# Windowed sink attention and gated linear attention, merged, with layer normalisation

A Trainium2 kernel in Tile, and a series of changes to it. Each change is traced through the code, then its result is given.

The kernel walks 2112 tokens in six chunks for windowed attention, then for two pairs of linear-attention heads, then in twelve passes of 352 columns for the gated merge, and last for the output projection with layer normalisation. Each projection by `proj` or `proj_t` runs on the tensor engine as three matmuls per block of 128 rows over hi and lo halves, and ScalarE and VectorE evacuate the result from PSUM tag `pd`; attention and state work uses tag `pa`. Attention and state work is queued in `side` and called by `tick()` between projections. Intermediate results pass through the DRAM tiles `gl_d`, `ua_d`, `ug_d` and `mg_d`. Dependencies tracked per tile order the engines, the tensor engine keeps code order, and tags `u`, `w` and `x` recycle their slots once all accessors of an old tile are done.

## The inputs

The reference program's inputs, by name, type and shape:

~~~text
x_prompt: float32 [1, 2048, 1024]
x_sample: float32 [8, 8, 1024]
cache_k: float32 [1, 8, 128, 2, 64]
cache_v: float32 [1, 8, 128, 2, 64]
state_gla: float32 [1, 8, 4, 128, 256]
rel_bias_table: float32 [32, 8]
w_in: float32 [1, 1024, 6416]
w_gk_up: float32 [1, 16, 512]
b_gk: float32 [1, 512]
attn_sink: float32 [1, 8]
gla_norm_w: float32 [1, 256]
w_pa: float32 [1, 512, 1024]
w_pg: float32 [1, 1024, 1024]
w_o: float32 [1, 1024, 1024]
ln_g: float32 [1, 1024]
ln_b: float32 [1, 1024]
~~~

## The kernel

This version passes the check below.

~~~python
import math
from collections import deque
from contextlib import ExitStack
import numpy as np
import concourse.bass as bass
import concourse.tile as tile
from concourse import mybir
from concourse.masks import make_identity
from concourse._compat import with_exitstack
F32 = mybir.dt.float32
F32R = mybir.dt.float32r
U32 = mybir.dt.uint32
AF = mybir.ActivationFunctionType
ALU = mybir.AluOpType
AX = mybir.AxisListType
PSUM = bass.MemoryType.PSUM
DRAM = bass.MemoryType.DRAM
P = 128
D = 1024
NP = 2048
NB = 8
TS = 8
NS = NB * TS
NT = NP + NS
NH = 8
G = 4
HD = 64
W = 128
KT = D // P
EPS = 1e-5
ALPHA = 2.0 ** 0.25
NEG = -1e30
GH = 4
HK = 128
HV = 256
CH = 64
CHUNKS = [(0, 384), (384, 384), (768, 384), (1152, 384), (1536, 256), (1792, 320)]
TM = 384
MCH = 352
LB = 384
NU = 30
NX = 20
NW = 70
@with_exitstack
def kernel_body(ctx, tc, io):
    nc = tc.nc
    mm = nc.tensor.matmul
    const = ctx.enter_context(tc.tile_pool(name="const", bufs=1))
    sb = ctx.enter_context(tc.tile_pool(name="sb", bufs=1))
    psd = ctx.enter_context(tc.tile_pool(name="psd", bufs=3, space=PSUM))
    psa = ctx.enter_context(tc.tile_pool(name="psa", bufs=5, space=PSUM))
    dram = ctx.enter_context(tc.tile_pool(name="dram", bufs=1, space=DRAM))
    ctx.enter_context(tc.manual_schedule(engines={mybir.EngineType.PE}))
    def pd():
        return psd.tile([P, 512], F32, tag="pd", name="pd")
    def pa():
        return psa.tile([P, 512], F32, tag="pa", name="pa")
    def wtile(dt=F32, name="w"):
        return sb.tile([P, D], dt, tag="w", name=name, bufs=28)
    def unit(dt=F32, name="u"):
        return sb.tile([P, TM], dt, tag="u", name=name, bufs=NU)
    def small(shape, name, bufs=3):
        return sb.tile(shape, F32, tag=name, name=name, bufs=bufs)
    ua_d = dram.tile([P, 4, NT], F32, name="ua_d")
    ug_d = dram.tile([P, 8, NT], F32, name="ug_d")
    mg_d = dram.tile([P, 8, NT], F32, name="mg_d")
    gl_d = dram.tile([32, NT], F32, name="gl_d")
    bs_d = dram.tile([NH, P, LB], F32, name="bs_d")
    side = deque()
    def at(d, fn):
        while len(side) <= d:
            side.append([])
        side[d].append(fn)
    def tick():
        if side:
            for fn in side.popleft():
                fn()
    def drain():
        while side:
            tick()
    def split(dst_h, dst_l, src):
        nc.scalar.copy(dst_h, src)
        nc.vector.tensor_tensor(dst_l, src, dst_h.bitcast(F32), ALU.subtract)
    wseq = [0, 10]
    wready = deque()
    def wload(n=1):
        for _ in range(n):
            i = wseq[0]
            if i >= wseq[1]:
                return
            wseq[0] += 1
            st = sb.tile([P, D], F32, tag="wst", name="wst", bufs=2)
            nc.sync.dma_start(st, io["wt"][i])
            hi = wtile(F32R, "wh")
            lo = wtile(F32R, "wl")
            split(hi, lo, st)
            wready.append((hi, lo))
    def wget():
        if not wready:
            wload()
        return wready.popleft()
    def load_split(src, k, t0, T, new):
        st = sb.tile([P, TM], F32, tag="xst", name="xst", bufs=3)
        nc.sync.dma_start(st[:, :T], src[:, k, t0:t0 + T])
        hi, lo = new(), new()
        split(hi[:, :T], lo[:, :T], st[:, :T])
        return hi, lo
    def load_x(src, t0, T):
        new = lambda: sb.tile([P, TM], F32R, tag="x", name="x", bufs=NX)
        return [load_split(src, k, t0, T, new) for k in range(KT)]
    def proj(ps, w, x, T, off=0):
        hi, lo = w
        n = len(x)
        for k in range(n):
            s = slice((off + k) * P, (off + k + 1) * P)
            xh, xl = x[k]
            mm(ps, hi[:, s], xh[:, :T], start=(k == 0), stop=False)
            mm(ps, hi[:, s], xl[:, :T], start=False, stop=False)
            mm(ps, lo[:, s], xh[:, :T], start=False, stop=(k == n - 1))
    def proj_t(ps, x, c0, n, w, N):
        per = D // N
        for k in range(KT):
            hi, lo = w[k // per]
            r = slice((k % per) * N, (k % per + 1) * N)
            xh, xl = x[k]
            xs = slice(c0, c0 + n)
            mm(ps, xh[:, xs], hi[:, r], start=(k == 0), stop=False)
            mm(ps, xl[:, xs], hi[:, r], start=False, stop=False)
            mm(ps, xh[:, xs], lo[:, r], start=False, stop=(k == KT - 1))
    def gate(dst, ps, T):
        th = unit(name="th")
        nc.scalar.activation(th[:, :T], ps, AF.Tanh, scale=0.5)
        nc.vector.scalar_tensor_tensor(dst[:, :T], th[:, :T], 1.0, ps, ALU.add, ALU.mult)
    wload()
    x = load_x(io["xT"], *CHUNKS[0])
    wload(2)
    ident = const.tile([P, P], F32, name="ident")
    make_identity(nc, ident)
    cmask = const.tile([P, P], F32, name="cmask")
    smask = const.tile([NS, NS], F32, name="smask")
    bsel = const.tile([NS, NB], F32, name="bsel")
    rmask = const.tile([P, TM], F32, name="rmask")
    smaskr = const.tile([P, NS], F32, name="smaskr")
    nw_h = const.tile([P, 2], F32, name="nw_h")
    mhalf = const.tile([P, 1], F32, name="mhalf")
    a_per = [const.tile([P, P], F32, name=f"aper{i}") for i in range(4)]
    as_per = const.tile([NS, NS], F32, name="asper")
    wgs = const.tile([P, KT, 32], F32R, name="wgs")
    wg = unit(name="wg")
    nc.gpsimd.dma_start(wg[:, :KT * 16].rearrange("p (k r) -> p k r", r=16), io["w_glr"])
    wgv = wg[:, :KT * 16].rearrange("p (k r) -> p k r", r=16)
    nc.scalar.copy(wgs[:, :, 0:16], wgv)
    nc.vector.tensor_tensor(wgs[:, :, 16:32], wgv, wgs[:, :, 0:16].bitcast(F32), ALU.subtract)
    for t, n in ((cmask, "c_causal"), (smask, "c_scausal"), (bsel, "c_bsel"), (rmask, "c_reset"),
                 (smaskr, "c_sreset"), (nw_h, "norm_w")):
        nc.gpsimd.dma_start(t, io[n])
    nc.vector.tensor_scalar(nw_h, nw_h, 0.5, None, op0=ALU.mult)
    nc.gpsimd.memset(mhalf, -0.5)
    for t in a_per + [as_per]:
        nc.gpsimd.memset(t, 0.0)
    sink = const.tile([P, NH], F32, name="sink")
    nsink = const.tile([P, NH], F32, name="nsink")
    sink_s = const.tile([P, 2], F32, name="sink_s")
    nsink_s = const.tile([P, 2], F32, name="nsink_s")
    st1 = {}
    def setup1():
        oneh, wneg, brow = unit(name="oneh"), unit(name="wneg"), unit(name="brow")
        rtab = small([32, NH], "rtab", 1)
        nc.gpsimd.dma_start(oneh[:32, :LB], io["c_onehot"])
        nc.gpsimd.dma_start(rtab, io["rel"])
        nc.gpsimd.dma_start(wneg[:NH, :LB], io["c_win"])
        nc.gpsimd.dma_start(sink, io["sink"].broadcast_to([P, NH]))
        ssel = unit(name="ssel")[:NH, :2 * P].rearrange("h (a p) -> h a p", a=2)
        scol = small([NH, 1], "scol", 1)
        nc.gpsimd.dma_start(ssel, io["c_ssel"])
        nc.gpsimd.dma_start(scol, io["sink"].rearrange("a h -> h a"))
        bps = pa()
        mm(bps[:NH, :LB], rtab, oneh[:32, :LB], start=True, stop=True)
        nc.vector.tensor_tensor(brow[:NH, :LB], bps[:NH, :LB], wneg[:NH, :LB], ALU.add)
        nc.gpsimd.dma_start(bs_d, brow[:NH, :LB].unsqueeze(1).broadcast_to([NH, P, LB]))
        sps = pa()
        for kv in range(2):
            mm(sps[:, kv:kv + 1], ssel[:, kv, :], scol, start=True, stop=True)
        nc.vector.tensor_copy(sink_s, sps[:, :2])
        nc.vector.tensor_scalar(nsink_s, sink_s, -1.0, None, op0=ALU.mult)
        nc.vector.tensor_scalar(nsink, sink, -1.0, None, op0=ALU.mult)
    def setup2():
        flat = bs_d.rearrange("h q j -> h (q j)")
        for kv in range(2):
            b = wtile(name="bias").rearrange("p (g k) -> p g k", g=G)
            for g in range(G):
                f = flat[kv * G + g, 127:127 + P * (LB - 1)].rearrange("(q j) -> q j", j=LB - 1)
                nc.gpsimd.dma_start(b[:, g, :], f[:, :2 * W])
            st1["bias", kv] = b
    def setup3():
        flat = bs_d.rearrange("h q j -> h (q j)")
        bias_s = unit(name="bias_s")[:, :2 * (W + TS)].rearrange("p (a k) -> p a k", a=2)
        for b in range(4):
            for h in range(NH):
                r = 32 * b + 8 * (h % G)
                f = flat[h, 127:127 + TS * (LB - 1)].rearrange("(q j) -> q j", j=LB - 1)
                nc.gpsimd.dma_start(bias_s[r:r + TS, h // G, :], f[:, :W + TS])
        st1["bias_s"] = bias_s
    def att_scores(A, bi, kv):
        pr = slice(kv * HD, (kv + 1) * HD)
        first = A["kprev"] is None and bi == 0
        k0 = W if first else 0
        kT = A["kT"]
        s = wtile(name="s").rearrange("p (g k) -> p g k", g=G)
        bias = st1["bias", kv]
        for g in range(0, G, 2):
            ps = pa().rearrange("p (a k) -> p a k", a=2)
            for j in range(2):
                q = A["q"][g + j][pr, bi * W:(bi + 1) * W]
                if bi > 0:
                    mm(ps[:, j, :], q, kT[pr, (bi - 1) * W:(bi + 1) * W], start=True, stop=True)
                else:
                    if not first:
                        kp, Tq = A["kprev"]
                        mm(ps[:, j, :W], q, kp[pr, Tq - W:Tq], start=True, stop=True)
                    mm(ps[:, j, W:], q, kT[pr, :W], start=True, stop=True)
            nc.vector.tensor_tensor(s[:, g:g + 2, k0:], ps[:, :, k0:], bias[:, g:g + 2, k0:], ALU.add)
        hs = slice(kv * G, (kv + 1) * G)
        nm, sm, es, rd = (small([P, G], n) for n in ("nm", "sm", "es", "rd"))
        nc.vector.tensor_reduce(nm, s[:, :, k0:], AX.X, ALU.max, negate=True)
        nc.vector.tensor_tensor(nm, nm, nsink[:, hs], ALU.min)
        for g in range(G):
            nc.scalar.activation(s[:, g, k0:], s[:, g, k0:], AF.Exp, bias=nm[:, g:g + 1], accum_out=sm[:, g:g + 1])
        nc.vector.tensor_tensor(es, sink[:, hs], nm, ALU.add)
        nc.scalar.activation(es, es, AF.Exp)
        nc.vector.tensor_tensor(es, es, sm, ALU.add)
        nc.vector.reciprocal(rd, es)
        for g in range(G):
            nc.vector.tensor_scalar(s[:, g, k0:], s[:, g, k0:], rd[:, g:g + 1], None, op0=ALU.mult)
        A["s", bi, kv] = s
    def att_trans(A, bi, kv):
        first = A["kprev"] is None and bi == 0
        s = A.pop(("s", bi, kv))
        pT = wtile(name="pT").rearrange("p (a q) -> p a q", a=2)
        for hf in range(1 if first else 0, 2):
            tp = pa()
            for g in range(G):
                nc.tensor.transpose(tp[:, g * P:(g + 1) * P], s[:, g, hf * W:(hf + 1) * W], ident)
            if hf:
                nc.vector.tensor_copy(pT[:, hf], tp)
            else:
                nc.scalar.copy(pT[:, hf], tp)
        A["pT", bi, kv] = pT
    def att_out(A, bi):
        first = A["kprev"] is None and bi == 0
        ot = pa()
        h0 = 1 if first else 0
        for hf in range(h0, 2):
            vb = A["vt"][:, bi] if hf else (A["vt"][:, bi - 1] if bi > 0 else A["vprev"])
            for kv in range(2):
                pr = slice(kv * HD, (kv + 1) * HD)
                mm(ot[pr, :], vb[:, pr], A["pT", bi, kv][:, hf], start=(hf == h0), stop=(hf == 1))
        for g in range(G):
            sl = A["sil"][g][:, bi * W:(bi + 1) * W]
            nc.vector.scalar_tensor_tensor(sl, ot[:, g * P:(g + 1) * P], 0.5, sl, ALU.mult, ALU.mult)
    def att_store(A, t0, T):
        for g in range(G):
            nc.sync.dma_start(ua_d[:, g, t0:t0 + T], A["sil"][g][:, :T])
    def samp_prep(A, Tp):
        sk = io["ck"].rearrange("b w c -> w b c")
        sv = io["cv"].rearrange("b w c -> w b c")
        kc = wtile(name="kc").rearrange("p (b c) -> p b c", b=NB)
        vc = wtile(name="vc").rearrange("p (b c) -> p b c", b=NB)
        nc.sync.dma_start(kc, sk)
        nc.sync.dma_start(vc, sv)
        nc.gpsimd.dma_start(io["o_ks"][:, 0:W - TS, :], io["ck"][:, TS:W, :])
        nc.gpsimd.dma_start(io["o_vs"][:, 0:W - TS, :], io["cv"][:, TS:W, :])
        kcT = wtile(name="kcT").rearrange("p (b c) -> p b c", b=NB)
        for b0 in range(0, NB, 4):
            tp = pa()
            for b in range(4):
                nc.tensor.transpose(tp[:, b * P:(b + 1) * P], kc[:, b0 + b, :], ident)
            nc.scalar.copy(kcT[:, b0:b0 + 4, :].rearrange("p b c -> p (b c)"), tp)
        A["kcT"], A["vc"] = kcT, vc
    def samp_rows(A, Tp):
        rows = unit(name="rows")
        tp = pa()
        for j, (src, dst) in enumerate(((A["kT"], io["o_ks"]), (A["vT"], io["o_vs"]))):
            nc.tensor.transpose(tp[:NS, j * P:(j + 1) * P], src[:, Tp:Tp + NS], ident)
        nc.tensor.transpose(tp[:, 2 * P:3 * P], A["kT"][:, Tp - W:Tp], ident)
        nc.vector.tensor_copy(rows[:NS, :2 * P], tp[:NS, :2 * P])
        nc.vector.tensor_copy(rows[:, 2 * P:], tp[:, 2 * P:3 * P])
        for j, dst in enumerate((io["o_ks"], io["o_vs"])):
            for b in range(NB):
                nc.gpsimd.dma_start(dst[b, W - TS:W, :], rows[b * TS:(b + 1) * TS, j * P:(j + 1) * P])
        nc.gpsimd.dma_start(io["o_kp"], rows[:, 2 * P:3 * P])
        nc.gpsimd.dma_start(io["o_vp"], A["vt"][:, Tp // W - 1])
        vn = wtile(name="vn").rearrange("p (b c) -> p b c", b=NB)[:TS]
        for b0 in range(0, NB, 4):
            tp = pa()
            for b in range(4):
                nc.tensor.transpose(tp[:TS, b * P:(b + 1) * P],
                                    A["vT"][:, Tp + (b0 + b) * TS:Tp + (b0 + b + 1) * TS], ident)
            nc.scalar.copy(vn[:, b0:b0 + 4, :].rearrange("p b c -> p (b c)"), tp[:TS, :])
        A["vn"] = vn
    def samp_scores(A, Tp, kv):
        NK = W + TS
        pr = slice(kv * HD, (kv + 1) * HD)
        if kv == 0:
            qs = unit(name="qs")[:, :NB * G * TS].rearrange("p (b g t) -> p b g t", g=G, t=TS)
            for g in range(G):
                nc.vector.tensor_copy(qs[:, :, g, :],
                                      A["q"][g][:, Tp:Tp + NS].rearrange("p (b t) -> p b t", t=TS))
            A["qs"] = qs
        qs = A["qs"]
        ss = unit(name="ss")[:, :2 * NK].rearrange("p (a k) -> p a k", a=2)
        for bg in range(2):
            sp = pa()
            for b4 in range(4):
                b = bg * 4 + b4
                lq = qs[pr, b, :, :].rearrange("p g t -> p (g t)")
                o = sp[32 * b4:32 * b4 + 32, :]
                tpos = (kv * HD, 32 * b4)
                mm(o[:, :W], lq, A["kcT"][pr, b, :], start=True, stop=True, tile_position=tpos)
                mm(o[:, W:NK], lq, A["kT"][pr, Tp + b * TS:Tp + (b + 1) * TS], start=True, stop=True,
                   tile_position=tpos)
            nc.vector.tensor_tensor(ss[:, bg, :], sp[:, :NK], st1["bias_s"][:, kv, :], ALU.add)
        nm, sm, e, rd = (small([P, 2], n) for n in ("nm", "sm", "es", "rd"))
        nc.vector.tensor_reduce(nm, ss, AX.X, ALU.max, negate=True)
        nc.vector.tensor_tensor(nm, nm, nsink_s[:, kv:kv + 1].broadcast_to([P, 2]), ALU.min)
        for bg in range(2):
            nc.scalar.activation(ss[:, bg, :], ss[:, bg, :], AF.Exp, bias=nm[:, bg:bg + 1],
                                 accum_out=sm[:, bg:bg + 1])
        nc.scalar.activation(e, nm, AF.Exp, bias=sink_s[:, kv:kv + 1])
        nc.vector.tensor_tensor(e, e, sm, ALU.add)
        nc.vector.reciprocal(rd, e)
        for bg in range(2):
            nc.vector.tensor_scalar(ss[:, bg, :], ss[:, bg, :], rd[:, bg:bg + 1], None, op0=ALU.mult)
        A["ss", kv] = ss
    def samp_trans(A, kv):
        NK = W + TS
        ss = A["ss", kv]
        tp = pa()
        for bg in range(2):
            nc.tensor.transpose(tp[:, bg * P:(bg + 1) * P], ss[:, bg, :W], ident)
            nc.tensor.transpose(tp[:TS, 256 + bg * P:256 + (bg + 1) * P], ss[:, bg, W:NK], ident)
        p12 = wtile(name="p12")
        nc.scalar.copy(p12[:, :256], tp[:, :256])
        nc.vector.tensor_copy(p12[:TS, 256:512], tp[:TS, 256:])
        A["p12", kv] = p12
    def samp_out(A, Tp):
        ot = pa()
        otv = ot.rearrange("p (b r) -> p b r", r=32)
        for b in range(NB):
            for kv in range(2):
                pr = slice(kv * HD, (kv + 1) * HD)
                p12 = A["p12", kv]
                mm(otv[pr, b, :], A["vc"][:, b, pr], p12[:, b * 32:(b + 1) * 32], start=True, stop=False)
                mm(otv[pr, b, :], A["vn"][:, b, pr], p12[:TS, 256 + b * 32:256 + (b + 1) * 32], start=False, stop=True)
        for g in range(G):
            sl = A["sil"][g][:, Tp:Tp + NS].rearrange("p (b t) -> p b t", t=TS)
            nc.vector.scalar_tensor_tensor(sl, otv[:, 0:NB, g * TS:(g + 1) * TS], 0.5, sl, ALU.mult, ALU.mult)
    def wcap(n):
        wseq[1] = n
    W1 = {}
    kprev = vprev = None
    for c, (t0, T) in enumerate(CHUNKS):
        last = c == len(CHUNKS) - 1
        Tp = T - (NS if last else 0)
        nblk = Tp // W
        if last:
            wcap(16)
        A = {"kprev": kprev, "vprev": vprev, "q": [], "sil": []}
        def wt1(key):
            if c == 0:
                W1[key] = wget()
                wload()
            return W1[key]
        def step(ps_use, w=None):
            if w is not None:
                ps = pd()
                proj(ps[:, :T], w, x, T)
                ps_use(ps[:, :T])
            if last:
                wload()
            tick()
        kT = unit(name="kT")
        step(lambda ps: nc.scalar.copy(kT[:, :T], ps), wt1("k"))
        A["kT"] = kT
        vT = unit(name="vT")
        vt = unit(name="vt").rearrange("p (b c) -> p b c", b=3)
        A["vT"], A["vt"] = vT, vt
        def vtrans(vT=vT, vt=vt, nblk=nblk):
            tp = pa()
            for i in range(nblk):
                nc.tensor.transpose(tp[:, i * P:(i + 1) * P], vT[:, i * P:(i + 1) * P], ident)
            nc.vector.tensor_copy(vt[:, :nblk].rearrange("p b c -> p (b c)"), tp[:, :nblk * P])
        step(lambda ps: nc.scalar.copy(vT[:, :T], ps), wt1("v"))
        at(1, vtrans)
        if c == 0:
            at(1, setup1)
            at(2, setup2)
            at(4, setup3)
        for g in range(G):
            qT = unit(name="qT")
            A["q"].append(qT)
            step(lambda ps: nc.scalar.mul(qT[:, :T], ps, HD ** -0.5), wt1(("q", g)))
        lag = 2 if c == 0 else 0
        for bi in range(nblk):
            o = lag + 1 + 3 * bi
            at(o, lambda A=A, bi=bi: att_scores(A, bi, 0))
            at(o + 1, lambda A=A, bi=bi: att_scores(A, bi, 1))
            at(o + 3, lambda A=A, bi=bi: att_trans(A, bi, 0))
            at(o + 4, lambda A=A, bi=bi: att_trans(A, bi, 1))
            at(o + 5, lambda A=A, bi=bi: att_out(A, bi))
        o = lag + 1 + 3 * (nblk - 1) + 5
        if last:
            at(0, lambda A=A, Tp=Tp: samp_rows(A, Tp))
            at(o - 3, lambda A=A, Tp=Tp: samp_prep(A, Tp))
            at(o - 1, lambda A=A, Tp=Tp: samp_scores(A, Tp, 0))
            at(o, lambda A=A, Tp=Tp: samp_scores(A, Tp, 1))
            at(o + 2, lambda A=A, Tp=Tp: (samp_trans(A, 0), samp_trans(A, 1)))
            at(o + 3, lambda A=A, Tp=Tp: samp_out(A, Tp))
            o += 3
        at(o, lambda A=A, t0=t0, T=T: att_store(A, t0, T))
        gl = unit(name="gl")
        ps = pd()
        for k in range(KT):
            mm(ps[:32, :T], wgs[:, k, :], x[k][0][:, :T], start=(k == 0), stop=False)
            mm(ps[:32, :T], wgs[:, k, :], x[k][1][:, :T], start=False, stop=(k == KT - 1))
        nc.scalar.copy(gl[:32, :T], ps[:32, :T])
        nc.sync.dma_start(gl_d[:, t0:t0 + T], gl[:32, :T])
        tick()
        for g in range(G):
            sil = unit(name="sil")
            A["sil"].append(sil)
            w = wt1(("ga", g))
            if g == G - 1:
                xn = load_x(io["xT"], *CHUNKS[(c + 1) % len(CHUNKS)])
            step(lambda ps: gate(sil, ps, T), w)
        x = xn
        kprev, vprev = (kT, T), vt[:, nblk - 1]
    R = {}
    def rings():
        R["Sb"] = wtile(name="Sb").rearrange("p (a v) -> p a v", a=4)
        ring = wtile(name="ring")
        R["on"] = [ring[:, i * HV:(i + 1) * HV] for i in range(2)]
        R["kT"] = [ring[:, 512 + i * P:512 + (i + 1) * P] for i in range(4)]
        R["a"] = a_per
    def samp_ring():
        qk = wtile(name="qk")
        R["qz"] = qk[:, :512].rearrange("p (b t) -> p b t", b=NB)
        R["kz"] = qk[:NS, 512:].rearrange("p (b k) -> p b k", b=4)
        nc.gpsimd.memset(R["qz"], 0.0)
    cnt = {"a": 0, "on": 0, "kT": 0}
    def rot(key):
        r = R[key][cnt[key] % len(R[key])]
        cnt[key] += 1
        return r
    sstate = {}
    def gla_z(B):
        c, j, T, Tp, nt, last = B["c"], B["j"], B["T"], B["Tp"], B["nt"], B["last"]
        nch = Tp // CH
        ps = pd()
        mm(ps[:, :T], B["wgk"][:, j * HK:(j + 1) * HK], B["g33"][:33, :T], start=True, stop=True)
        a, b = unit(name="ga"), unit(name="gb")
        nc.scalar.activation(a[:, :T], ps[:, :T], AF.Abs)
        nc.scalar.activation(a[:, :T], a[:, :T], AF.Exp, scale=-1.0)
        nc.scalar.activation(a[:, :T], a[:, :T], AF.Ln, bias=1.0)
        nc.vector.scalar_tensor_tensor(a[:, :T], ps[:, :T], 0.0, a[:, :T], ALU.min, ALU.subtract)
        nc.vector.tensor_tensor_scan(b[:, :Tp], rmask[:, :Tp], a[:, :Tp], 0.0, ALU.mult, ALU.add)
        if last:
            nc.vector.tensor_tensor_scan(b[:, Tp:T], smaskr, a[:, Tp:T], 0.0, ALU.mult, ALU.add)
        eb, en, ek = unit(name="eb"), unit(name="en"), unit(name="ek")
        for (o, n, L) in ([(0, nch, CH)] + ([(Tp, NB, TS)] if last else [])):
            bv = b[:, o:o + n * L].rearrange("p (c l) -> p c l", l=L)
            nc.vector.tensor_tensor(ek[:, o:o + n * L].rearrange("p (c l) -> p c l", l=L),
                                    bv[:, :, L - 1:L].broadcast_to([P, n, L]), bv, ALU.subtract)
        nc.scalar.activation(en[:, :T], b[:, :T], AF.Exp, scale=-1.0 / 16)
        nc.scalar.activation(ek[:, :T], ek[:, :T], AF.Exp, scale=1.0 / 16)
        nc.scalar.activation(eb[:, :T], b[:, :T], AF.Exp, scale=1.0 / 16)
        ebl = eb[:, :Tp].rearrange("p (i c l) -> p i c l", c=2, l=CH)
        m1, m2, e01 = small([P, 3, 2], "m1"), small([P, 3, 2], "m2"), small([P, 3], "e01")
        nc.gpsimd.memset(m1[:, :, 0:1], 1.0)
        nc.gpsimd.memset(m2[:, :, 1:2], 1.0)
        nc.vector.tensor_copy(m1[:, :nt, 1:2], ebl[:, :, 0, CH - 1:CH])
        nc.vector.tensor_copy(m2[:, :nt, 0:1], ebl[:, :, 1, CH - 1:CH])
        nc.vector.tensor_tensor(e01[:, :nt].unsqueeze(2), m1[:, :nt, 1:2], m2[:, :nt, 0:1], ALU.mult)
        if last:
            e8 = small([P, NB], "e8", 2)
            nc.vector.tensor_copy(e8.unsqueeze(2), eb[:, Tp:T].rearrange("p (c l) -> p c l", l=TS)[:, :, TS - 1:TS])
            B["e8"] = e8
        B.update(qt=eb, kt=en, kd=ek, m1=m1, m2=m2, e01=e01)
    def gla_k(B, ps):
        T, Tp, nt = B["T"], B["Tp"], B["nt"]
        nc.vector.tensor_tensor(B["kt"][:, :T], ps, B["kt"][:, :T], ALU.mult)
        nc.vector.tensor_tensor(B["kd"][:, :T], ps, B["kd"][:, :T], ALU.mult)
        k2 = unit(name="k2")
        v = lambda t: t[:, :Tp].rearrange("p (c l) -> p c l", l=CH)
        nc.vector.tensor_tensor(
            v(k2), v(B["kd"]),
            B["m2"][:, :nt].rearrange("p i c -> p (i c)").unsqueeze(2).broadcast_to([P, 2 * nt, CH]), ALU.mult)
        B["k2"] = k2
    def gla_q(B, ps):
        T, Tp, nt = B["T"], B["Tp"], B["nt"]
        nc.vector.scalar_tensor_tensor(B["qt"][:, :T], ps, HK ** -0.5, B["qt"][:, :T], ALU.mult, ALU.mult)
        qi = unit(name="qi")
        v = lambda t: t[:, :Tp].rearrange("p (c l) -> p c l", l=CH)
        nc.vector.tensor_tensor(
            v(qi), v(B["qt"]),
            B["m1"][:, :nt].rearrange("p i c -> p (i c)").unsqueeze(2).broadcast_to([P, 2 * nt, CH]), ALU.mult)
        B["qi"] = qi
    def gla_a(B, i):
        ts = slice(i * P, (i + 1) * P)
        c0 = slice(i * P, i * P + CH)
        c1 = slice(i * P + CH, (i + 1) * P)
        ap = pa()
        mm(ap[:, :P], B["kt"][:, ts], B["qt"][:, ts], start=True, stop=True)
        mm(ap[:CH, P:P + CH], B["kd"][:, c0], B["qt"][:, c1], start=True, stop=True)
        nc.tensor.transpose(ap[:, 256:256 + P], B["k2"][:, ts], ident)
        A_ = rot("a")
        nc.vector.copy_predicated(A_, cmask.bitcast(U32), ap[:, :P])
        nc.scalar.copy(A_[:CH, CH:], ap[:CH, P:P + CH])
        kT2 = rot("kT")
        nc.scalar.copy(kT2, ap[:, 256:256 + P])
        B["a", i] = (A_, kT2)
    def gla_norm(B, key, o, n):
        on = rot("on")
        sq = small([P, 1], "sq")
        nc.scalar.activation(on[:n], o, AF.Square, scale=1.0 / 16, accum_out=sq[:n])
        nc.gpsimd.tensor_scalar(sq[:n], sq[:n], EPS, None, op0=ALU.add)
        nc.gpsimd.tensor_tensor(sq[:n], sq[:n], mhalf[:n], ALU.pow)
        nc.scalar.mul(on[:n], o, sq[:n])
        B["on", key] = on
    def gla_b(B, i):
        j = B["j"]
        ts = slice(i * P, (i + 1) * P)
        A_, kT2 = B["a", i]
        gvh = B["gv"][i][:, :HV]
        S = sstate.get((B["hp"], j))
        op = pa()
        if S is not None:
            mm(op[:, :HV], B["qi"][:, ts], S[0], start=True, stop=False)
        mm(op[:, :HV], A_, gvh, start=(S is None), stop=True)
        sp = pa()
        mm(sp[:, :HV], kT2, gvh, start=True, stop=True)
        pp = 0 if S is None else 1 - S[1]
        Sn = R["Sb"][:, 2 * j + pp, :]
        if S is None:
            nc.vector.tensor_copy(Sn, sp[:, :HV])
        else:
            nc.vector.scalar_tensor_tensor(Sn, S[0], B["e01"][:, i:i + 1], sp[:, :HV], ALU.mult, ALU.add)
        sstate[B["hp"], j] = (Sn, pp)
        gla_norm(B, i, op[:, :HV], P)
    def gla_c(B, i, n, c0):
        on = B["on", i]
        tp = pa()
        for m in range(2):
            nc.tensor.transpose(tp[:, m * P:m * P + n], on[:n, m * P:(m + 1) * P], ident[:n, :n])
        for m in range(2):
            sg = B["sg"][m][:, c0:c0 + n]
            nc.vector.scalar_tensor_tensor(sg, tp[:, m * P:m * P + n], nw_h[:, m:m + 1], sg, ALU.mult, ALU.mult)
    def gla_store(B):
        h = B["hp"] * 2 + B["j"]
        for m in range(2):
            nc.sync.dma_start(ug_d[:, 2 * h + m, B["t0"]:B["t0"] + B["T"]], B["sg"][m][:, :B["T"]])
    def samp_a(B):
        Tp, T = B["Tp"], B["T"]
        st = slice(Tp, T)
        ap = pa()
        mm(ap[:NS, :NS], B["kt"][:, st], B["qt"][:, st], start=True, stop=True)
        nc.tensor.transpose(ap[:NS, P:2 * P], B["kd"][:, st], ident)
        nc.vector.copy_predicated(as_per, smask.bitcast(U32), ap[:NS, :NS])
        kdT = unit(name="kdT")[:NS, :HK]
        nc.scalar.copy(kdT, ap[:NS, P:2 * P])
        for b in range(NB):
            nc.vector.tensor_copy(R["qz"][:, b, b * TS:(b + 1) * TS], B["qt"][:, Tp + b * TS:Tp + (b + 1) * TS])
        B["kdT"] = kdT
        h = B["hp"] * 2 + B["j"]
        for bh in (0, 4):
            S0 = sb.tile([P, D], F32, tag="wst", name="S0", bufs=2).rearrange("p (b v) -> p b v", b=4)
            nc.sync.dma_start(S0, io["state"][bh:bh + 4, h].rearrange("b k v -> k b v"))
            B["S0", bh] = S0
    def samp_b(B, bh):
        h = B["hp"] * 2 + B["j"]
        gvh = B["gv"][B["nt"]][:NS, :HV]
        S0 = B["S0", bh]
        nc.vector.tensor_tensor(R["kz"], B["kdT"].unsqueeze(1).broadcast_to([NS, 4, HK]),
                                bsel[:, bh:bh + 4].unsqueeze(2).broadcast_to([NS, 4, HK]), ALU.mult)
        if bh == 0:
            B["ops"] = pa()
            mm(B["ops"][:NS, :HV], as_per, gvh, start=True, stop=False)
        for b in range(4):
            mm(B["ops"][:NS, :HV], R["qz"][:, bh + b, :], S0[:, b, :], start=False, stop=(bh + b == NB - 1))
        for b0 in range(0, 4, 2):
            sp = pa()
            for b in range(b0, b0 + 2):
                mm(sp[:, (b - b0) * HV:(b - b0 + 1) * HV], R["kz"][:, b, :], gvh, start=True, stop=True)
            for b in range(b0, b0 + 2):
                o = sp[:, (b - b0) * HV:(b - b0 + 1) * HV]
                nc.vector.scalar_tensor_tensor(S0[:, b, :], S0[:, b, :], B["e8"][:, bh + b:bh + b + 1], o,
                                               ALU.mult, ALU.add)
        nc.sync.dma_start(io["o_ss"][bh:bh + 4, h].rearrange("b k v -> k b v"), S0)
        if bh + 4 == NB:
            gla_norm(B, "s", B["ops"][:NS, :HV], NS)
    for hp in range(2):
        W2 = {}
        wcap(22 + 12 * hp)
        wgk = unit(name="wgk")[:33, :2 * HK]
        nc.sync.dma_start(wgk, io["w_gk"][:, hp * 2 * HK:(hp + 1) * 2 * HK])
        for c, (t0, T) in enumerate(CHUNKS):
            last = c == len(CHUNKS) - 1
            Tp = T - (NS if last else 0)
            nt = Tp // P
            if last:
                wcap(34 + 12 * hp)
            g33 = unit(name="g33")
            nc.gpsimd.memset(g33[32:33, :], 1.0)
            nc.sync.dma_start(g33[0:32, :T], gl_d[:, t0:t0 + T])
            for j in range(2):
                B = dict(c=c, j=j, hp=hp, t0=t0, T=T, Tp=Tp, nt=nt, last=last, wgk=wgk, g33=g33, gv=[], sg=[])
                def wt2(*key):
                    if c == 0:
                        W2[key] = wget()
                    return W2[key]
                gla_z(B)
                tick()
                wv = [wt2("v", j, 0), wt2("v", j, 1)]
                for i in range((T + P - 1) // P):
                    n = min(P, T - i * P)
                    ps = pd()
                    proj_t(ps[:n, :HV], x, i * P, n, wv, HV)
                    gv = unit(name="gv")
                    nc.scalar.copy(gv[:n, :HV], ps[:n, :HV])
                    B["gv"].append(gv)
                    tick()
                if last:
                    wload(2)
                ps = pd()
                proj(ps[:, :T], wt2("k", j), x, T)
                gla_k(B, ps[:, :T])
                if last:
                    wload()
                tick()
                ps = pd()
                proj(ps[:, :T], wt2("q", j), x, T)
                gla_q(B, ps[:, :T])
                if last:
                    wload()
                elif c == 0 and j == 0:
                    wload(2)
                tick()
                for m in range(2):
                    sg = unit(name="sg")
                    B["sg"].append(sg)
                    w = wt2("g", j, m)
                    if j == 1 and m == 1:
                        if last and hp == 1:
                            xn = load_x(io["xT"], 0, MCH)
                        else:
                            xn = load_x(io["xT"], *CHUNKS[(c + 1) % len(CHUNKS)])
                    ps = pd()
                    proj(ps[:, :T], w, x, T)
                    gate(sg, ps[:, :T], T)
                    if last:
                        wload()
                    elif c == 0 and j == 0:
                        wload(2)
                    tick()
                drain()
                if hp == 0 and c == 0 and j == 0:
                    rings()
                if last and j == 0:
                    samp_ring()
                for i in range(nt):
                    at(i, lambda B=B, i=i: gla_a(B, i))
                    at(i + 1, lambda B=B, i=i: gla_b(B, i))
                    at(i + 3, lambda B=B, i=i: gla_c(B, i, P, i * P))
                if last:
                    at(nt, lambda B=B: nc.sync.dma_start(io["o_sp"][B["hp"] * 2 + B["j"]],
                                                         sstate[B["hp"], B["j"]][0]))
                    at(nt - 1, lambda B=B: samp_a(B))
                    at(nt + 1, lambda B=B: samp_b(B, 0))
                    at(nt + 2, lambda B=B: samp_b(B, 4))
                    at(nt + 4, lambda B=B: gla_c(B, "s", NS, B["Tp"]))
                    at(nt + 4, lambda B=B: gla_store(B))
                else:
                    at(nt + 2, lambda B=B: gla_store(B))
            x = xn
    T = MCH
    for hf in range(2):
        W3 = {}
        for t0 in range(0, NT, T):
            last = t0 + T >= NT
            if last:
                wcap(62 if hf == 0 else 70)
            def wt3(*key):
                if t0 == 0:
                    W3[key] = wget()
                return W3[key]
            def dense(w, xx, off=0):
                ps = pd()
                proj(ps[:, :T], w, xx, T, off)
                return ps[:, :T]
            newu = lambda: unit(F32R, "us")
            if t0 == 0 and hf == 0:
                ua = [load_split(ua_d, k, t0, T, newu) for k in range(4)]
            ta = []
            for m in range(4):
                w = wt3("ra", m)
                ps = dense(w, x)
                t = unit(name="ta")
                nc.scalar.activation(t[:, :T], ps, AF.Tanh, scale=0.5)
                if last:
                    wload()
                tick()
                if m % 2 == 0:
                    wp_ = wt3("pa", m // 2)
                ps = dense(wp_, ua, (m % 2) * 4)
                nc.vector.scalar_tensor_tensor(t[:, :T], t[:, :T], 1.0, ps, ALU.add, ALU.mult)
                ta.append(t)
                if last and m % 2:
                    wload()
                tick()
            if t0 == 0 and hf == 0:
                drain()
                wcap(48)
                wload(2)
            ug = [load_split(ug_d, k, t0, T, newu) for k in range(8)]
            if not (last and hf == 1):
                ua = [load_split(ua_d, k, 0 if last else t0 + T, T, newu) for k in range(4)]
            for m in range(4):
                w = wt3("rg", m)
                if m == 3:
                    nt0 = t0 + T
                    if not last:
                        xn = load_x(io["xT"], nt0, T)
                    elif hf == 0:
                        xn = load_x(io["xT"], 0, T)
                    else:
                        xn = load_x(mg_d, 0, TM)
                ps = dense(w, x)
                t = unit(name="tg")
                nc.scalar.activation(t[:, :T], ps, AF.Tanh, scale=0.5)
                if last:
                    wload()
                tick()
                ps = dense(wt3("pg", m), ug)
                nc.vector.scalar_tensor_tensor(t[:, :T], t[:, :T], 1.0, ps, ALU.add, ALU.mult)
                nc.gpsimd.tensor_tensor(ta[m][:, :T], ta[m][:, :T], t[:, :T], ALU.add)
                nc.sync.dma_start(mg_d[:, hf * 4 + m, t0:t0 + T], ta[m][:, :T])
                if last:
                    wload()
                tick()
            x = xn
    drain()
    wo = [[wget() for _ in range(4)] for _ in range(2)]
    lng, lnb = wtile(name="lng"), wtile(name="lnb")
    nc.sync.dma_start(lng, io["ln_g"].broadcast_to([P, D]))
    nc.sync.dma_start(lnb, io["ln_b"].broadcast_to([P, D]))
    for t0 in range(0, NT, TM):
        for c0 in range(0, min(TM, NT - t0), P):
            n = min(P, NT - t0 - c0)
            xr = wtile(name="xr")
            nc.sync.dma_start(xr[:n], io["x"][t0 + c0:t0 + c0 + n])
            z = wtile(name="z")
            bst = small([P, 2, 6], "bst", 2)
            lastc = c0 + P >= min(TM, NT - t0)
            if lastc and t0 + TM < NT:
                xn = load_x(mg_d, t0 + TM, min(TM, NT - t0 - TM))
            for nh in range(2):
                ps = pd()
                proj_t(ps[:n], x, c0, n, wo[nh], 512)
                zs = z[:n, nh * 512:(nh + 1) * 512]
                nc.vector.scalar_tensor_tensor(zs, xr[:n, nh * 512:(nh + 1) * 512], 2.0 * ALPHA, ps[:n],
                                               ALU.mult, ALU.add)
                nc.vector.bn_stats(bst[:n, nh], zs)
            mv = small([P, 2], "mv", 2)
            nc.vector.bn_aggr(mv[:n], bst[:n].rearrange("p a s -> p (a s)"))
            rs = small([P, 2], "rs", 2)
            nc.gpsimd.tensor_scalar(rs[:n, 0:1], mv[:n, 1:2], 4.0 * EPS, None, op0=ALU.add)
            nc.gpsimd.tensor_tensor(rs[:n, 0:1], rs[:n, 0:1], mhalf[:n], ALU.pow)
            nc.vector.tensor_scalar(rs[:n, 1:2], mv[:n, 0:1], rs[:n, 0:1], -1.0, op0=ALU.mult, op1=ALU.mult)
            nc.scalar.activation(z[:n], z[:n], AF.Identity, bias=rs[:n, 1:2], scale=rs[:n, 0:1])
            nc.vector.tensor_tensor(z[:n], z[:n], lng[:n], ALU.mult)
            nc.vector.tensor_tensor(z[:n], z[:n], lnb[:n], ALU.add)
            nc.sync.dma_start(io["o_y"][t0 + c0:t0 + c0 + n], z[:n])
        x = xn
def _consts():
    f = np.float32
    n = np.arange(W + 1)
    nf = np.maximum(n, 1).astype(f)
    large = 16 + (np.log(nf / f(16)) / f(math.log(8.0)) * f(16)).astype(np.int32)
    bucket = np.where(n < 16, n, np.minimum(large, 31))
    onehot = np.zeros((32, LB), f)
    win = np.full((NH, LB), NEG, f)
    for j in range(127, 256):
        onehot[bucket[255 - j], j] = 1.0
        win[:, j] = 0.0
    r = np.arange(P)
    causal = ((r[:, None] <= r[None, :]) & (r[:, None] // CH == r[None, :] // CH)).astype(f)
    s = np.arange(NS)
    scausal = ((s[:, None] <= s[None, :]) & (s[:, None] // TS == s[None, :] // TS)).astype(f)
    bsel = (s[:, None] // TS == np.arange(NB)[None, :]).astype(f)
    reset = np.broadcast_to((np.arange(TM) % CH != 0).astype(f), (P, TM)).copy()
    sreset = np.broadcast_to((s % TS != 0).astype(f), (P, NS)).copy()
    ssel = np.zeros((NH, 2, P), f)
    for kv in range(2):
        for p in range(P):
            ssel[kv * G + (p // TS) % G, kv, p] = 1.0
    return dict(c_onehot=onehot, c_win=win, c_causal=causal, c_scausal=scausal, c_bsel=bsel,
                c_reset=reset, c_sreset=sreset, c_ssel=ssel)
def _layout(i):
    a = {k: np.asarray(v) for k, v in i.items()}
    x = np.concatenate([a["x_prompt"].reshape(NP, D), a["x_sample"].reshape(NS, D)], 0)
    w = a["w_in"][0]
    sp = np.cumsum([512, 128, 128, 512, 512, 512, 1024, 1024, 16, 1024])
    q, k, v, ga, gq, gk, gv, gg, glr, ra, rg = np.split(w, sp, axis=1)
    def cm(m):
        return m.reshape(-1, P, P).transpose(1, 0, 2).reshape(P, -1)
    def rows(m, k0):
        return m.reshape(KT, P, 512)[k0:k0 + 2].transpose(1, 0, 2).reshape(P, -1)
    def heads(m, g):
        m = m.reshape(D, 2, G, HD)
        return m[:, :, g, :].reshape(D, P)
    pa = a["w_pa"][0].reshape(2, G, HD, D).transpose(1, 0, 2, 3).reshape(G * P, D)
    pg = a["w_pg"][0]
    wo = a["w_o"][0]
    t = [cm(k), cm(v)] + [cm(heads(q, g)) for g in range(G)] + [cm(heads(ga, g)) for g in range(G)]
    for h in range(GH):
        vh = gv[:, h * HV:(h + 1) * HV].reshape(2, 4, P, HV).transpose(0, 2, 1, 3).reshape(2, P, D)
        t += [vh[0], vh[1], cm(gk[:, h * HK:(h + 1) * HK]), cm(gq[:, h * HK:(h + 1) * HK])]
        t += [cm(gg[:, h * HV + m * P:h * HV + (m + 1) * P]) for m in range(2)]
    for hf in range(2):
        cs = [slice((hf * 4 + m) * P, (hf * 4 + m + 1) * P) for m in range(4)]
        for m in range(4):
            t.append(cm(ra[:, cs[m]]))
            if m % 2 == 0:
                t.append(np.concatenate([cm(pa[:, cs[m]]), cm(pa[:, cs[m + 1]])], 1))
        for m in range(4):
            t += [cm(rg[:, cs[m]]), cm(pg[:, cs[m]])]
    for nh in range(2):
        t += [rows(wo[:, nh * 512:(nh + 1) * 512], k0) for k0 in range(0, KT, 2)]
    out = dict(
        wt=np.stack(t),
        xT=x.reshape(NT, KT, P).transpose(2, 1, 0),
        x=x,
        w_glr=glr.reshape(KT, P, 16).transpose(1, 0, 2),
        w_gk=np.concatenate([a["w_gk_up"][0], a["w_gk_up"][0], a["b_gk"]], 0),
        norm_w=a["gla_norm_w"][0].reshape(2, P).T,
        rel=a["rel_bias_table"],
        sink=a["attn_sink"],
        ck=a["cache_k"][0].reshape(NB, W, P),
        cv=a["cache_v"][0].reshape(NB, W, P),
        state=a["state_gla"][0],
        ln_g=a["ln_g"],
        ln_b=a["ln_b"],
    )
    out.update(_consts())
    return {k: np.ascontiguousarray(v) for k, v in out.items()}
_OUTS = dict(o_y=(NT, D), o_kp=(W, P), o_vp=(W, P), o_sp=(GH, HK, HV), o_ks=(NB, W, P), o_vs=(NB, W, P),
             o_ss=(NB, GH, HK, HV))
def kernel(**inputs):
    import concourse.bacc as _bacc
    from concourse.bass_utils import run_bass_kernel_spmd as _run
    nc = _bacc.Bacc("TRN2", target_bir_lowering=False, num_devices=1)
    arrays = _layout(inputs)
    io = {}
    for k, v in arrays.items():
        io[k] = nc.dram_tensor(k, v.shape, mybir.dt.from_np(v.dtype), kind="ExternalInput").ap()
    for k, s in _OUTS.items():
        io[k] = nc.dram_tensor(k, s, F32, kind="ExternalOutput").ap()
    with tile.TileContext(nc) as tc:
        kernel_body(tc, io)
    r = _run(nc, [arrays], core_ids=[0]).results[0]
    y = r["o_y"]
    return (
        y[:NP].reshape(1, NP, D),
        y[NP:].reshape(NB, TS, D),
        r["o_kp"].reshape(1, 1, W, 2, HD),
        r["o_vp"].reshape(1, 1, W, 2, HD),
        r["o_sp"].reshape(1, 1, GH, HK, HV),
        r["o_ks"].reshape(1, NB, W, 2, HD),
        r["o_vs"].reshape(1, NB, W, 2, HD),
        r["o_ss"].reshape(1, NB, GH, HK, HV),
    )
~~~

## The check

Each version is built for the chip and then run in the instruction-level simulator with its race detector on. The run must end, and the outputs must be finite and agree with the reference within bounds. A version can fail by a data race (a PSUM bank conflict among them), a semaphore race, a deadlock, NaN or inf, wrong values, a read of memory that it has not written, or a refusal by the build. The simulator fills memory that was never written with NaN and refuses most reads of bytes that still belong to an earlier tile. Tile gives a tile its slot at its first write; tiles of one tag take their slots in the order in which the code first writes them, while other ready work may be reordered; a deadlock over slots is found when the kernel is built.

## Change 1, to the kernel above

~~~diff
--- before.py
+++ after.py
@@ -283,8 +283,7 @@
         for j, (src, dst) in enumerate(((A["kT"], io["o_ks"]), (A["vT"], io["o_vs"]))):
             nc.tensor.transpose(tp[:NS, j * P:(j + 1) * P], src[:, Tp:Tp + NS], ident)
         nc.tensor.transpose(tp[:, 2 * P:3 * P], A["kT"][:, Tp - W:Tp], ident)
-        nc.vector.tensor_copy(rows[:NS, :2 * P], tp[:NS, :2 * P])
-        nc.vector.tensor_copy(rows[:, 2 * P:], tp[:, 2 * P:3 * P])
+        nc.vector.tensor_copy(rows, tp[:, :3 * P])
         for j, dst in enumerate((io["o_ks"], io["o_vs"])):
             for b in range(NB):
                 nc.gpsimd.dma_start(dst[b, W - TS:W, :], rows[b * TS:(b + 1) * TS, j * P:(j + 1) * P])
~~~

The two copies from `tp` into `rows` in `samp_rows` become one copy over all partitions and all `3 * P` columns. Two things are to be checked: whether every element of `tp[:, :3 * P]` that the copy reads has been written by the three transposes, and whether the output DMAs take from `rows` only elements that hold transposed keys or values.

`tp` comes from `pa()`, whose tag has five slots. The two transposes of `src[:, Tp:Tp + NS]` write `tp[:NS, j * P:(j + 1) * P]`; `NS` is 64, so they fill partitions 0 to 63 of columns 0 to 255. The third writes `tp[:, 2 * P:3 * P]`, all 128 partitions of columns 256 to 383. Partitions 64 to 127 of columns 0 to 255 receive nothing. By the last chunk the five `pa` slots have been reused many times, so these 64 by 256 elements are still the bytes of an earlier `pa` tile. `nc.vector.tensor_copy(rows, tp[:, :3 * P])` reads them, and that read is refused.

The DMAs to `o_ks` and `o_vs` take `rows[b * TS:(b + 1) * TS, j * P:(j + 1) * P]` with `b` up to 7, which is rows 0 to 63. `o_kp` takes `rows[:, 2 * P:3 * P]`, and `o_vp` does not use `rows`. All of these hold transposed keys or values. On a chip the stale words would reach `rows` and go no further, so only the simulator's rule is broken, at the copy from `tp`.

Verdict: it reads memory that it has not written, or goes out of bounds.

Result: the version read memory that it had not written, or went out of bounds.

~~~text
RuntimeError: Attempt to read data for psum tensor pa_3555 (id: 195) accessed memory that's potentially conflicting with
  - pa_3399 (line 57, id: 186)
~~~

## Change 2, to the kernel above

~~~diff
--- before.py
+++ after.py
@@ -38,7 +38,7 @@
 TM = 384
 MCH = 352
 LB = 384
-NU = 30
+NU = 29
 NX = 20
 NW = 70
 @with_exitstack
@@ -99,15 +99,15 @@
         if not wready:
             wload()
         return wready.popleft()
-    def load_split(src, k, t0, T, new):
-        st = sb.tile([P, TM], F32, tag="xst", name="xst", bufs=3)
+    def load_split(src, k, t0, T, new, stage=None):
+        st = stage() if stage else sb.tile([P, TM], F32, tag="xst", name="xst", bufs=4)
         nc.sync.dma_start(st[:, :T], src[:, k, t0:t0 + T])
         hi, lo = new(), new()
         split(hi[:, :T], lo[:, :T], st[:, :T])
         return hi, lo
-    def load_x(src, t0, T):
+    def load_x(src, t0, T, stage=None):
         new = lambda: sb.tile([P, TM], F32R, tag="x", name="x", bufs=NX)
-        return [load_split(src, k, t0, T, new) for k in range(KT)]
+        return [load_split(src, k, t0, T, new, stage) for k in range(KT)]
     def proj(ps, w, x, T, off=0):
         hi, lo = w
         n = len(x)
@@ -132,7 +132,7 @@
         nc.scalar.activation(th[:, :T], ps, AF.Tanh, scale=0.5)
         nc.vector.scalar_tensor_tensor(dst[:, :T], th[:, :T], 1.0, ps, ALU.add, ALU.mult)
     wload()
-    x = load_x(io["xT"], *CHUNKS[0])
+    x = load_x(io["xT"], *CHUNKS[0], stage=unit)
     wload(2)
     ident = const.tile([P, P], F32, name="ident")
     make_identity(nc, ident)
@@ -436,6 +436,16 @@
         x = xn
         kprev, vprev = (kT, T), vt[:, nblk - 1]
     R = {}
+    def gate_in(hp, c):
+        t0, T = CHUNKS[c]
+        if c == 0:
+            R["wgk"] = unit(name="wgk")[:33, :2 * HK]
+            nc.sync.dma_start(R["wgk"], io["w_gk"][:, hp * 2 * HK:(hp + 1) * 2 * HK])
+        g33 = unit(name="g33")
+        nc.gpsimd.memset(g33[32:33, :], 1.0)
+        nc.sync.dma_start(g33[0:32, :T], gl_d[:, t0:t0 + T])
+        return g33
+    g33 = gate_in(0, 0)
     def rings():
         R["Sb"] = wtile(name="Sb").rearrange("p (a v) -> p a v", a=4)
         ring = wtile(name="ring")
@@ -601,25 +611,19 @@
     for hp in range(2):
         W2 = {}
         wcap(22 + 12 * hp)
-        wgk = unit(name="wgk")[:33, :2 * HK]
-        nc.sync.dma_start(wgk, io["w_gk"][:, hp * 2 * HK:(hp + 1) * 2 * HK])
         for c, (t0, T) in enumerate(CHUNKS):
             last = c == len(CHUNKS) - 1
             Tp = T - (NS if last else 0)
             nt = Tp // P
             if last:
                 wcap(34 + 12 * hp)
-            g33 = unit(name="g33")
-            nc.gpsimd.memset(g33[32:33, :], 1.0)
-            nc.sync.dma_start(g33[0:32, :T], gl_d[:, t0:t0 + T])
             for j in range(2):
-                B = dict(c=c, j=j, hp=hp, t0=t0, T=T, Tp=Tp, nt=nt, last=last, wgk=wgk, g33=g33, gv=[], sg=[])
+                B = dict(c=c, j=j, hp=hp, t0=t0, T=T, Tp=Tp, nt=nt, last=last, wgk=R["wgk"], g33=g33, gv=[], sg=[])
                 def wt2(*key):
                     if c == 0:
                         W2[key] = wget()
                     return W2[key]
                 gla_z(B)
-                tick()
                 wv = [wt2("v", j, 0), wt2("v", j, 1)]
                 for i in range((T + P - 1) // P):
                     n = min(P, T - i * P)
@@ -650,6 +654,10 @@
                     B["sg"].append(sg)
                     w = wt2("g", j, m)
                     if j == 1 and m == 1:
+                        if not last:
+                            g33 = gate_in(hp, c + 1)
+                        elif hp == 0:
+                            g33 = gate_in(1, 0)
                         if last and hp == 1:
                             xn = load_x(io["xT"], 0, MCH)
                         else:
@@ -704,6 +712,8 @@
             for m in range(4):
                 w = wt3("ra", m)
                 ps = dense(w, x)
+                if m == 0 and not (t0 == 0 and hf == 0):
+                    ug = [load_split(ug_d, k, t0, T, newu) for k in range(8)]
                 t = unit(name="ta")
                 nc.scalar.activation(t[:, :T], ps, AF.Tanh, scale=0.5)
                 if last:
@@ -721,7 +731,8 @@
                 drain()
                 wcap(48)
                 wload(2)
-            ug = [load_split(ug_d, k, t0, T, newu) for k in range(8)]
+            if t0 == 0 and hf == 0:
+                ug = [load_split(ug_d, k, t0, T, newu) for k in range(8)]
             if not (last and hf == 1):
                 ua = [load_split(ua_d, k, 0 if last else t0 + T, T, newu) for k in range(4)]
             for m in range(4):
~~~

Unit slots drop to 29, `xst` gains a buffer, the first `x` stages through `unit`, `gate_in` prefetches `g33` and `wgk`, most `ug` loads move earlier, and the tick after `gla_z` goes. Two things are to be checked: whether 29 `u` slots suffice in the new first-write order, and whether each `g33` and `ug` load follows the `gl_d` and `ug_d` stores it reads.

In the merge loop `ua` is four hi and lo pairs, 8 `u` tiles, and `ug` is 16. A later pass writes `ug` after its first `ra` projection, when the old `ug` has had its last reader, the `pg` projection at `m` = 3: 24 tiles. Four `ta` make 28. The next `ua` follows `dense(wp_, ua, (m % 2) * 4)` at `m` = 3, which ends the old one, and one `tg` makes 29. Where attention meets the first head, the 12 attention tiles still to be read (`kT`, `vt`, four `qT`, four `sil`, `bias_s` and the preceding chunk's `vt`), `qs`, two `ss`, `wgk`, `g33`, the head's ten and a `th` total 28 even if none of these retired; `ga` and `gb` end in `gla_z`, before `qs` and `ss`. Later, two heads of ten with both `g33`, both `wgk`, `kdT` and a `th` total 26. Between attention chunks, and in the first merge pass with the last head's ten and `kdT` beside `ua` and `ta`, fewer are live. So 29 slots serve every first write in code order.

All six stores to `gl_d` stand in the attention loop, ahead of `gate_in(0, 0)`. The last `gla_store` sits at index `nt + 4` = 6 of `side`, and the first pass has eight ticks and a `drain()` before its `ug` load. Later passes load after that. Tracked dependencies on the DRAM tiles make each load wait.

Verdict: it passes the check.

Result: the version passed the check.

## Change 3, to the kernel above

~~~diff
--- before.py
+++ after.py
@@ -39,7 +39,7 @@
 MCH = 352
 LB = 384
 NU = 30
-NX = 20
+NX = 18
 NW = 70
 @with_exitstack
 def kernel_body(ctx, tc, io):
@@ -571,15 +571,11 @@
         for b in range(NB):
             nc.vector.tensor_copy(R["qz"][:, b, b * TS:(b + 1) * TS], B["qt"][:, Tp + b * TS:Tp + (b + 1) * TS])
         B["kdT"] = kdT
-        h = B["hp"] * 2 + B["j"]
-        for bh in (0, 4):
-            S0 = sb.tile([P, D], F32, tag="wst", name="S0", bufs=2).rearrange("p (b v) -> p b v", b=4)
-            nc.sync.dma_start(S0, io["state"][bh:bh + 4, h].rearrange("b k v -> k b v"))
-            B["S0", bh] = S0
     def samp_b(B, bh):
         h = B["hp"] * 2 + B["j"]
         gvh = B["gv"][B["nt"]][:NS, :HV]
-        S0 = B["S0", bh]
+        S0 = wtile(name="S0").rearrange("p (b v) -> p b v", b=4)
+        nc.sync.dma_start(S0, io["state"][bh:bh + 4, h].rearrange("b k v -> k b v"))
         nc.vector.tensor_tensor(R["kz"], B["kdT"].unsqueeze(1).broadcast_to([NS, 4, HK]),
                                 bsel[:, bh:bh + 4].unsqueeze(2).broadcast_to([NS, 4, HK]), ALU.mult)
         if bh == 0:
@@ -590,9 +586,8 @@
         for b0 in range(0, 4, 2):
             sp = pa()
             for b in range(b0, b0 + 2):
-                mm(sp[:, (b - b0) * HV:(b - b0 + 1) * HV], R["kz"][:, b, :], gvh, start=True, stop=True)
-            for b in range(b0, b0 + 2):
                 o = sp[:, (b - b0) * HV:(b - b0 + 1) * HV]
+                mm(o, R["kz"][:, b, :], gvh, start=True, stop=True)
                 nc.vector.scalar_tensor_tensor(S0[:, b, :], S0[:, b, :], B["e8"][:, bh + b:bh + b + 1], o,
                                                ALU.mult, ALU.add)
         nc.sync.dma_start(io["o_ss"][bh:bh + 4, h].rearrange("b k v -> k b v"), S0)
@@ -698,8 +693,7 @@
                 proj(ps[:, :T], w, xx, T, off)
                 return ps[:, :T]
             newu = lambda: unit(F32R, "us")
-            if t0 == 0 and hf == 0:
-                ua = [load_split(ua_d, k, t0, T, newu) for k in range(4)]
+            ua = ug = None
             ta = []
             for m in range(4):
                 w = wt3("ra", m)
@@ -709,6 +703,8 @@
                 if last:
                     wload()
                 tick()
+                if m == 0:
+                    ua = [load_split(ua_d, k, t0, T, newu) for k in range(4)]
                 if m % 2 == 0:
                     wp_ = wt3("pa", m // 2)
                 ps = dense(wp_, ua, (m % 2) * 4)
@@ -722,8 +718,6 @@
                 wcap(48)
                 wload(2)
             ug = [load_split(ug_d, k, t0, T, newu) for k in range(8)]
-            if not (last and hf == 1):
-                ua = [load_split(ua_d, k, 0 if last else t0 + T, T, newu) for k in range(4)]
             for m in range(4):
                 w = wt3("rg", m)
                 if m == 3:
~~~

`NX` drops to 18, `S0` is loaded in `samp_b` from tag `w`, its matmuls alternate with state updates, and `ua` is loaded in each pass after the first `ra` projection. Two things are to be checked: whether the 28 `w` slots hold `S0` beside the weights, `Sb`, `ring` and `qk`, and whether `load_x` waits with 18 `x` slots only on projections that can proceed.

Twelve weights as hi and lo take 24 `w` slots, `Sb` and `ring` take two, and `qk` one: 27. `S0` is the 28th. When `samp_b(B, 4)` of `j` = 0 is called at the `k` tick, the used `v` and `k` weights have been replaced by `wload`, so the weights are again 24. For `j` = 1 it is called beside the twelve weights of the next head pair or of the first merge pass, whose `wload(2)` stands after `drain()`. The first `S0` ends with its `o_ss` DMA, before the second is loaded, so 28 slots suffice.

`x` occupies 16 of 18 slots when `load_x` starts. One new pair gets slots, and the next waits for `x[0]`. In the chunk and merge loops the weight is fetched before `load_x`, and the projection after it, the last reader of `x`, needs only that weight and a `pd` slot. In the output loop `wo` is resident. The projections therefore proceed and free `x`.

`ua` now lives only until `pa` at `m` = 3, so 16 `ug`, four `ta` and one `tg` follow it. The alternated matmul into `sp` clears written-bits, leaving the first half's data intact.

Verdict: it passes the check.

Result: the version passed the check.

## Change 4, on top of change 2

~~~diff
--- before.py
+++ after.py
@@ -611,14 +611,19 @@
     for hp in range(2):
         W2 = {}
         wcap(22 + 12 * hp)
+        wgk = unit(name="wgk")[:33, :2 * HK]
+        nc.sync.dma_start(wgk, io["w_gk"][:, hp * 2 * HK:(hp + 1) * 2 * HK])
         for c, (t0, T) in enumerate(CHUNKS):
             last = c == len(CHUNKS) - 1
             Tp = T - (NS if last else 0)
             nt = Tp // P
             if last:
                 wcap(34 + 12 * hp)
+            g33 = unit(name="g33")
+            nc.gpsimd.memset(g33[32:33, :], 1.0)
+            nc.sync.dma_start(g33[0:32, :T], gl_d[:, t0:t0 + T])
             for j in range(2):
-                B = dict(c=c, j=j, hp=hp, t0=t0, T=T, Tp=Tp, nt=nt, last=last, wgk=R["wgk"], g33=g33, gv=[], sg=[])
+                B = dict(c=c, j=j, hp=hp, t0=t0, T=T, Tp=Tp, nt=nt, last=last, wgk=wgk, g33=g33, gv=[], sg=[])
                 def wt2(*key):
                     if c == 0:
                         W2[key] = wget()
~~~

The head loop again allocates and loads its own `wgk` and `g33`, while the `gate_in` calls stay. Two things are to be checked: whether the 29 `u` slots also serve the tiles that `gate_in` writes and nothing reads, and whether each `B` receives the `g33` and `wgk` of its own chunk and `hp`.

A `g33` from `gate_in` has two accessors, the memset and the DMA, and its `wgk` has one. Release depends on accessors only, so each holds its slot just until its DMA is done. There are twelve such calls. At `j == 1 and m == 1` the live tiles are at most nine of the current head, two `sg` of the preceding one, and the loop's `wgk`: 12. `gate_in` adds at most two, which makes at most 14 of 29. The first call meets 12 attention tiles. The merge loop, where 8 `ua`, 16 `ug`, four `ta` and one `tg` fill all 29 slots, calls `gate_in` nowhere.

The loop's `wgk` loads columns `hp * 2 * HK:(hp + 1) * 2 * HK` at the head of each `hp`. Its `g33` sets row 32 to 1.0 and loads `gl_d[:, t0:t0 + T]` at the head of each chunk. A `gate_in` call inside the head loop does rebind the name `g33`, but only after both `B` dictionaries of the chunk exist and both `gla_z` calls have been made. The next chunk binds it again before building a `B`. `B` takes `wgk=wgk`, so `R["wgk"]` has no reader.

Verdict: it passes the check.

Result: the version passed the check.

## Change 5, to the kernel above

~~~diff
--- before.py
+++ after.py
@@ -722,8 +722,6 @@
                 wcap(48)
                 wload(2)
             ug = [load_split(ug_d, k, t0, T, newu) for k in range(8)]
-            if not (last and hf == 1):
-                ua = [load_split(ua_d, k, 0 if last else t0 + T, T, newu) for k in range(4)]
             for m in range(4):
                 w = wt3("rg", m)
                 if m == 3:
~~~

The load of `ua` for the following pass is removed, leaving the one under `t0 == 0 and hf == 0`. Two things are to be checked: whether `ua` holds columns `t0:t0 + T` of `ua_d` in every pass that projects it, and whether the 30 `u` slots suffice for the lifetime `ua` now has beside `ug`, `ta` and `tg`.

The remaining assignment `ua = [load_split(ua_d, k, t0, T, newu) for k in range(4)]` stands under `t0 == 0 and hf == 0`, so `ua` holds columns 0 to 351 of `ua_d`. There are twelve passes: `t0` runs over 0, 352, 704, 1056, 1408 and 1760 for each `hf`. Every pass calls `dense(wp_, ua, (m % 2) * 4)` with `T` = 352, so each read meets written bytes and nothing is refused. The two passes with `t0` = 0 are right. In the other ten, the `ra` gate of tokens `t0` onward multiplies the projected attention of tokens 0 to 351. The product goes through `ta` into `mg_d[:, hf * 4 + m, t0:t0 + T]`.

The 8 tiles of `ua` now live until the last pass. With 16 of `ug`, four `ta` and one `tg` they make 29 of 30 `u` slots, so no first write is stuck.

The output loop multiplies `mg_d` by `wo`. Rows 352 to 2111 of `o_y`, the 64 sample rows included, carry attention of the wrong tokens; the state and cache outputs do not read `ua`.

Verdict: it gives wrong values.

Result: the version gave wrong values.

~~~text
output 0 (1, 2048, 1024): relative error 1.422e-01 (under 2e-2 is asked for); farthest at (0, 713, 673): 0.2846755385398865 for -0.701928436756134
output 1 (8, 8, 1024): relative error 1.458e-01 (under 2e-2 is asked for); farthest at (3, 2, 747): -2.1747260093688965 for -1.3626290559768677
output 2 (1, 1, 128, 2, 64): relative error 5.879e-07 (under 2e-2 is asked for); farthest at (0, 0, 0, 1, 41): -2.702730417251587 for -2.702725410461426
output 3 (1, 1, 128, 2, 64): relative error 6.049e-07 (under 2e-2 is asked for); farthest at (0, 0, 115, 1, 54): 2.850985050201416 for 2.8509907722473145
output 4 (1, 1, 4, 128, 256): relative error 2.490e-06 (under 2e-2 is asked for); farthest at (0, 0, 1, 33, 132): -13.065229415893555 for -13.065313339233398
[cut]
~~~

## Change 6, to the kernel above

~~~diff
--- before.py
+++ after.py
@@ -590,9 +590,8 @@
         for b0 in range(0, 4, 2):
             sp = pa()
             for b in range(b0, b0 + 2):
-                mm(sp[:, (b - b0) * HV:(b - b0 + 1) * HV], R["kz"][:, b, :], gvh, start=True, stop=True)
-            for b in range(b0, b0 + 2):
                 o = sp[:, (b - b0) * HV:(b - b0 + 1) * HV]
+                mm(o, R["kz"][:, b, :], gvh, start=True, stop=True)
                 nc.vector.scalar_tensor_tensor(S0[:, b, :], S0[:, b, :], B["e8"][:, bh + b:bh + b + 1], o,
                                                ALU.mult, ALU.add)
         nc.sync.dma_start(io["o_ss"][bh:bh + 4, h].rearrange("b k v -> k b v"), S0)
~~~

In `samp_b` the two loops over `b` merge, so each matmul into a half of `sp` is followed at once by its update of `S0`. Two things are to be checked: whether the second `start=True` matmul into the bank of `sp` is ordered against the vector read of the first half, and whether every update of `S0[:, b, :]` follows the `B["ops"]` matmul reading it.

`sp` is one `pa` tile of 512 fp32 columns, a full 2 KiB bank, and each `o` is a half of 256 columns. The matmul for `b0` is a complete group, `start=True, stop=True`, and the vector update reads that half. The matmul for `b0 + 1` touches the same bank, and same-bank accesses of one tensor by two engines are serialised, so it waits for the vector read. That read depends on the first matmul and on work that stands ahead of it in the code, so no circle arises. The Trainium skill's page "PSUM — Partial Sum Buffer" states that `first_mm` clears the written-bits of the bank and leaves the data; the first half is finished and accumulates no further. `B["ops"]`, whose group stays open after the call with `bh` = 0, is a different `pa` tile in another bank.

The loop `for b in range(4):` issues all four `B["ops"]` matmuls on `S0[:, b, :]` before `for b0 in range(0, 4, 2):` begins. Each update writes the `S0[:, b, :]` that one of them reads, and this tracked write-after-read makes VectorE wait for it. The `o_ss` DMA follows all four updates. Both loops cover `b` = 0 to 3 with the same operands, so the values are unchanged.

Verdict: it passes the check.

Result: the version passed the check.
